# A change to a kernel

A Trainium2 kernel in Tile. Each change is traced through the code before it is run; then its result is given, and at the end why.

## The inputs

From the reference program:

~~~python
D_MODEL = 2048
BATCH = 1
SEQ = 256
DEPTH = 2
CTX_LEN = 256
GRID_W = 64
CHUNK = 128
EPS = 1e-6
A_HEADS = 4
A_DIM = 128
A_WIDTH = A_HEADS * A_DIM
B_HEADS = 8
B_KV_HEADS = 2
HEAD_DIM = 128
B_GROUP = B_HEADS // B_KV_HEADS
B_WIDTH = B_HEADS * HEAD_DIM
B_KV_WIDTH = B_KV_HEADS * HEAD_DIM
WINDOW = 128
ROPE_THETA = 10000.0
ROPE_FREQS = HEAD_DIM // 4
C_GROUPS = 4
C_DIM = 128
C_WIDTH = C_GROUPS * C_DIM
MIX_WIDTH = A_WIDTH + B_WIDTH + C_WIDTH
SPLIT_SIZES = (A_WIDTH, A_WIDTH, A_WIDTH, B_WIDTH, B_KV_WIDTH, B_KV_WIDTH, B_WIDTH, C_WIDTH, C_WIDTH)
IN_COLS = 3 * A_WIDTH + 2 * B_WIDTH + 2 * B_KV_WIDTH + 2 * C_WIDTH
NEG_INF = -1e30
kernel_name = "hybrid_gmlp_swa_fnet_diffusion_trunk"
_drawn_inputs = setup_inputs
def setup_inputs(seed: int = 0) -> dict:
    key = jax.random.key(seed)
    ks = jax.random.split(key, 20)
    nrm = jax.random.normal
    f32 = jnp.float32
    return {
        "x": nrm(ks[0], (BATCH, SEQ, D_MODEL), f32),
        "c": nrm(ks[1], (BATCH, D_MODEL), f32),
        "ctx": nrm(ks[2], (BATCH, CTX_LEN, D_MODEL), f32),
        "c_ctx": nrm(ks[3], (D_MODEL,), f32),
        "w_mod": nrm(ks[4], (DEPTH, D_MODEL, 3 * D_MODEL), f32) * D_MODEL ** -0.5,
        "b_mod": nrm(ks[5], (DEPTH, 3 * D_MODEL), f32) * 0.01,
        "g_pre": 1.0 + 0.01 * nrm(ks[6], (DEPTH, D_MODEL), f32),
        "g_post": 1.0 + 0.01 * nrm(ks[7], (DEPTH, D_MODEL), f32),
        "w_in": nrm(ks[8], (DEPTH, D_MODEL, IN_COLS), f32) * D_MODEL ** -0.5,
        "w_out": nrm(ks[9], (DEPTH, MIX_WIDTH, D_MODEL), f32) * MIX_WIDTH ** -0.5,
        "g_sgu": 1.0 + 0.01 * nrm(ks[10], (DEPTH, A_WIDTH), f32),
        "w_sgu": nrm(ks[11], (DEPTH, A_HEADS, CHUNK, CHUNK), f32) * CHUNK ** -0.5,
        "b_sgu": nrm(ks[12], (DEPTH, A_HEADS, CHUNK), f32) * 0.01,
        "sink": nrm(ks[13], (DEPTH, B_HEADS), f32) * 0.5,
        "w_fourier": nrm(ks[14], (DEPTH, C_GROUPS, C_DIM, C_DIM), f32) * C_DIM ** -0.5,
        "b_fourier": nrm(ks[15], (DEPTH, C_GROUPS, C_DIM), f32) * 0.01,
    }
def setup_inputs(seed=0):
    import zlib
    import numpy as np
    out = dict(_drawn_inputs(seed))
    spreads = {}
    factors = {'b_mod': 3.051,
     'g_pre': 5.301,
     'g_post': 7.411,
     'g_sgu': 8.0,
     'b_sgu': 8.0,
     'sink': 8.0,
     'b_fourier': 8.0}
    for name, (base, spread) in spreads.items():
        noise = np.random.default_rng([zlib.crc32(name.encode()), seed]).standard_normal(out[name].shape)
        drawn = base * np.exp(spread * noise) if base else spread * noise
        out[name] = __import__('jax').numpy.asarray(drawn.astype(out[name].dtype))
    for name, factor in factors.items():
        out[name] = (out[name] * factor).astype(out[name].dtype)
    return out
~~~

## The kernel

This version passes the check below. Parts that the changes do not touch are left out, as marked.

~~~python
from contextlib import ExitStack
import concourse.bass as bass
import concourse.tile as tile
from concourse import mybir
from concourse._compat import with_exitstack
F32 = mybir.dt.float32
F32R = mybir.dt.float32r
BF16 = mybir.dt.bfloat16
AF = mybir.ActivationFunctionType
ALU = mybir.AluOpType
P = 128
D = 2048
KT = D // P
S = 256
T = 2 * S
EPS = 1e-6
SCALE = 128 ** -0.5
NEG = -1e30
ORDER = [0, 1, 2, 3, 12, 13, 14, 15, 4, 5, 6, 7, 8, 9, 10, 11]
PAIRS, ALONE = [0], list(range(KT))
COL = dict(au=0, av=512, ag=1024, q=1536, k=2560, v=2816, bg=3072, cx=4096, cg=4608)
def units():
    u = []
    u += [("av", COL["av"], 512, 4 * i, 4) for i in range(4)]
    u += [("au01", COL["au"], 256, 8 * i, 8) for i in range(2)]
    u += [(f"au{h}", COL["au"] + 128 * h, 128, 0, 16) for h in (2, 3)]
    u += [(f"cx{h}", COL["cx"] + 128 * h, 128, 0, 16) for h in range(4)]
    u += [(f"ag{h}", COL["ag"] + 128 * h, 128, 0, 16) for h in range(4)]
# ... lines 29 to 34 left out
UNITS = units()
UIDX = {}
for _i, _u in enumerate(UNITS):
    UIDX.setdefault(_u[0], []).append(_i)
CONST = [("ident", 128), ("sel", 2), ("selq", 32), ("cos", 256), ("sin", 256), ("cc", 128), ("sc", 128),
# ... lines 40 to 44 left out
NCONST = _o
NFIRST = 162
NKEEP = COFF["m0"][0]
VEC = [("bmod", 48), ("gpre", 16), ("gpost", 16), ("gsgu", 4), ("bf", 4)]
# ... lines 49 to 52 left out
NVEC = _o
@with_exitstack
def trunk_kernel(ctx: ExitStack, tc: tile.TileContext, xT, xhalf, cT, wss, wsl, wmod, win, wout0, wout1, const, vec, rows,
                 wmat, bs, sink, out):
    nc = tc.nc
    V, A, G, PE, DMA = nc.vector, nc.scalar, nc.gpsimd, nc.tensor, nc.sync
    pool = ctx.enter_context(tc.tile_pool(name="sb", bufs=1))
    psum = ctx.enter_context(tc.tile_pool(name="ps", bufs=1, space=bass.MemoryType.PSUM))
    W2K = 7
    cnt = [0]
    def sb(shape, dt, tag, bufs=1):
        cnt[0] += 1
        return pool.tile(shape, dt, tag=tag, bufs=bufs, name=f"{tag}_{cnt[0]}")
    def w2k(shape, dt=F32):
        return sb(shape, dt, "w2k", W2K)
    def mm_ps(name="mm"):
        cnt[0] += 1
        return psum.tile([P, 512], F32, tag="mm", bufs=6, name=f"ps_{name}_{cnt[0]}")
    def ms_ps(name="ms"):
        cnt[0] += 1
        return psum.tile([P, 512], F32, tag="ms", bufs=2, name=f"ps_{name}_{cnt[0]}")
# ... lines 74 to 87 left out
        def __init__(self, n):
            self.n = n
        def __enter__(self):
            self.p = tc.cur_priority
            tc.cur_priority = self.p + self.n
        def __exit__(self, *a):
            tc.cur_priority = self.p
    def cc(name):
        o, w = COFF[name]
        return cst[:, o - P:o - P + w]
    def vc(l, name):
        o, w = VOFF[name]
        return vecs[:, l, o:o + w]
# ... lines 101 to 106 left out
    def mod_cols(l, cb, ps8):
        what, j0 = cb // 4, (cb % 4) * 4
        b = vc(l, "bmod")[:, cb * 4:cb * 4 + 4].unsqueeze(2).to_broadcast([P, 4, 2])
        sl = slice(j0, j0 + 4)
        if what == 0:
            V.tensor_tensor(out=sh[l][:, sl], in0=ps8, in1=b, op=ALU.add)
        else:
            dst = (gs[l] if what == 1 else gg0)[:, sl]
            g = vc(l, "gpre" if what == 1 else "gpost")[:, sl].unsqueeze(2).to_broadcast([P, 4, 2])
            V.scalar_tensor_tensor(out=dst, in0=ps8, scalar=1.0 if what == 1 else 0.0, in1=b,
                                   op0=ALU.add, op1=ALU.add)
            V.tensor_tensor(out=dst, in0=dst, in1=g, op=ALU.mult)
    def mod_start(k0, nk):
        ps = ms_ps("mod")
        n = 2 * P * nk
        for kg in range(4):
            src = wss[PAIRS.index(k0), kg] if nk == 2 else wsl[ALONE.index(k0), kg]
            if nk == 1:
                odd = ("hh14 hl14", "hh15 hl15") if k0 < 8 else ("yo0 yo1", "yo2 yo3")
                tags = (("mraw", "mraw", "macc", "vv"), ("mg", "mgl") + odd)[k0 % 2][kg]
            else:
                tags = " ".join(f"{t}{8 + 2 * kg + i}" for i in range(2) for t in ("hh", "hl"))
            tags = tags.split()
            ws, step = [], 4 // len(tags)
            for kk, tag in zip(range(0, 4, step), tags):
                w = sb([P, step, n], F32, tag, 2 if tag == "mraw" else 1)
                DMA.dma_start(w, src[:, kk:kk + step])
                ws += [w[:, i] for i in range(step)]
            for kk in range(4):
                PE.matmul(ps[32 * kk:32 * kk + 32, 0:n], cpad[:, kg * 4 + kk], ws[kk], start=kg == 0,
                          stop=kg == 3, tile_position=(0, 32 * kk))
            if kg < 3:
                yield
        r = w2k([P, n])
        V.transpose(r, ps[:, 0:n])
        yield
        ps = ms_ps("modc")
        rv = r.rearrange("p (j q c) -> p j q c", q=4, c=32)
        for q in range(4):
            PE.matmul(ps[32 * q:32 * q + 32, 0:4 * nk], cc("selq"), rv[:, :, q, 0:2], start=True, stop=True,
                      tile_position=(0, 32 * q))
        v = ps[:, 0:4 * nk].rearrange("p (j s) -> p j s", s=2)
        sl = slice(k0, k0 + nk)
        bm = vc(0, "bmod")
        def wide(c):
            return c.unsqueeze(2).to_broadcast([P, nk, 2])
        V.scalar_tensor_tensor(out=gs[0][:, sl], in0=v[:, 0:nk], scalar=1.0, in1=wide(bm[:, 16 + k0:16 + k0 + nk]),
                               op0=ALU.add, op1=ALU.add)
        V.tensor_tensor(out=gs[0][:, sl], in0=gs[0][:, sl], in1=wide(vc(0, "gpre")[:, sl]), op=ALU.mult)
        V.tensor_tensor(out=sh[0][:, sl], in0=v[:, nk:2 * nk], in1=wide(bm[:, sl]), op=ALU.add)
    def mod_dve(l, cb, red):
        acc = sb([P, 2, 512], F32, "macc")
        for kg in range(4):
            for kk in range(4):
                if kk % 2 == 0:
                    w = sb([P, 2, 512], F32, "mraw", 2)
                    DMA.dma_start(w, wmod[(cb - 8) if l == 0 else 4 + cb, kg][:, kk:kk + 2])
                for s in range(2):
                    c = cs[:, kg * 4 + kk, s:s + 1]
                    if kg == 0 and kk == 0:
                        V.tensor_scalar(out=acc[:, s], in0=w[:, kk % 2], scalar1=c, scalar2=None, op0=ALU.mult)
                    else:
                        V.scalar_tensor_tensor(out=acc[:, s], in0=w[:, kk % 2], scalar=c, in1=acc[:, s],
                                               op0=ALU.mult, op1=ALU.add)
                if kk % 2 and (kg < 3 or kk < 3):
                    yield
        t = sb([P, 2, 512], F32, "mraw", 2)
        for s in range(2):
            V.transpose(t[:, s], acc[:, s])
            V.tensor_reduce(out=red[:, s], in_=t[:, s].rearrange("p (b j) -> p b j", j=32),
                            axis=mybir.AxisListType.X, op=ALU.add)
        yield
    def mod_four(l, cbs):
        red = sb([P, 4, 2, 16], F32, "red", 2)
        for i, cb in enumerate(cbs):
            yield from mod_dve(l, cb, red[:, i])
        later.add(mod_end(l, cbs, red), 45.0)
    def mod_end(l, cbs, red):
        ps = ms_ps("modc")
        for q in range(4):
            PE.matmul(ps[32 * q:32 * q + 32, 0:32], cc("selq"),
                      red.rearrange("p c s (j q) -> p c s j q", q=4)[:, :, :, :, q], start=True, stop=True,
                      tile_position=(0, 32 * q))
        for i, cb in enumerate(cbs):
            mod_cols(l, cb, ps[:, 8 * i:8 * i + 8].rearrange("p (s j) -> p j s", s=2))
        yield 0.0
    def mod_gate1():
        for c, tag in enumerate(("ctrh", "ctrl", "nstrh", "nstrl")):
            acc = sb([P, 512], F32, tag)
            for kk in range(KT):
                if kk % 2 == 0:
                    w = sb([P, 2, 512], F32, "mraw", 2)
                    DMA.dma_start(w, wmod[12 + c, kk // 4][:, kk % 4:kk % 4 + 2])
                if kk == 0:
                    V.tensor_scalar(out=acc, in0=w[:, 0], scalar1=cs[:, 0, 0:1], scalar2=None, op0=ALU.mult)
                else:
                    V.scalar_tensor_tensor(out=acc, in0=w[:, kk % 2], scalar=cs[:, kk, 0:1], in1=acc,
                                           op0=ALU.mult, op1=ALU.add)
                if kk % 2 and kk < KT - 1:
                    yield
            g1.append(acc)
            yield
    def gate1(c):
        r = [sb([P, 512], F32, tag) for tag in ("ws", "bsb")]
        for i in range(2):
            DMA.dma_start(r[i], rows[None, i, c * 512:(c + 1) * 512].to_broadcast([P, 512]))
        ps = ms_ps("gate")
        PE.matmul(ps, ones, g1[c], start=True, stop=True)
        V.tensor_tensor(out=g1[c], in0=r[0], in1=ps, op=ALU.add)
        V.tensor_tensor(out=g1[c], in0=g1[c], in1=r[1], op=ALU.mult)
    def mod_rest():
        yield from mod_four(0, range(8, 12))
        yield from mod_four(1, range(4, 8))
        yield from mod_four(1, range(0, 4))
        while "acc" not in state:
            yield
        yield from mod_gate1()
    state = {"ctx": [], "phase": "", "owed": 0.0}
    mods = mod_rest()
    LAG = 400
    YF = [5.0, 2.8], [6.0, 5.2]
    RATE = dict(au0=2, cx0=2.2, ag0=2.2, cg0=2.2, k0=2, v0=2, q0=1.8, bg0=2.2, out0=2.8,
                k1=2.5, v1=2.5, q1=1, bg1=0.3, out1=1.4)
    NEAR = [0] * 14 + [1, 2, 3]
    LOADS = [1, 1, 1, 2, 1, 1, 1, 1, 1, 0, 2, 0, 1, 1, 1, 0]
    SPLITS = [1, 1, 1, 2, 0, 1, 0, 2, 1, 1, 0, 2, 0, 1, 1, 1]
    MIDDLE, NEXT = 3, 5
    LOWC = 60
    YT = 3.0
    GATES = {4: 0}, {0: 1}, {0: 2, 14: 3}, {}
    YH = 2.0
    NX, LATE = 4, 6
    YX, YR, YC, YE = 1.0, 0.8, 1.5, 5.0
    YQ, YA, YB = [5.5, 6.0], [10.0, 8.0], [3.8, 4.0]
    def pace():
        state["owed"] += RATE.get(state["phase"], 0.0) / 2
        while state["owed"] >= 1:
            state["owed"] -= 1
            with low(LAG), tc.issue_after(W.last.ins):
                next(mods, None)
    class Later:
        def __init__(self):
            self.now, self.tasks = 0.0, []
        def add(self, gen, delay=0.0):
            self.tasks.append([self.now + delay, gen])
        def step(self, t):
            d = next(t[1], None)
            if d is None:
                self.tasks.remove(t)
            else:
                t[0] = max(t[0], self.now) + d
        def tick(self, dt):
            self.now += dt
            for t in list(self.tasks):
                if t[0] <= self.now:
                    self.step(t)
        def flush(self):
            while self.tasks:
                self.step(min(self.tasks, key=lambda t: t[0]))
    later = Later()
    HELD = 3
    NHI, NLO, NRAW = 4, 4, 3
    TAIL = [(("mraw", 2), ("mraw", 2)), (("macc", 1), ("ws bsb", 1)),
            (("yo8 yo9", 1), ("yo10 yo11", 1)), (("yo12 yo13", 1), ("yo14 yo15", 1))]
    AU2 = [(("hh12 hl12", 1), ("hh13 hl13", 1)), (("yo4 yo5", 1), ("yo6 yo7", 1))]
    BACK = 8
    class Stream:
        AHEAD = 3
        def __init__(self):
            self.src, self.out, self.pos, self.stop = [], [], 0, 0
            self.raws = []
            self.place, self.behind = {}, {}
            for l in range(2):
                def half(name, i, h):
                    return win[l, UIDX[name][i], h]
                for i in range(2):
                    a = [half("av", 2 * i, 0), half("au01", i, 0), half("av", 2 * i, 1),
                         half("av", 2 * i + 1, 0), half("au01", i, 1), half("av", 2 * i + 1, 1)]
                    if l == 0:
                        a.insert(3 - i, half("au2", 0, i))
                        self.place[len(self.src) + 3 - i] = AU2[i]
                    self.src += a
                for i, u in enumerate(UNITS):
                    if u[0] not in ("av", "au01") + ("au2",) * (l == 0):
                        self.src += [win[l, i, 0], win[l, i, 1]]
                if l == 0:
                    self.src += [wout0[j, i] for j in range(KT) for i in range(2)]
                else:
                    self.src += [wout1[c, i] for c in range(4) for i in range(8)]
                if l == 0:
                    n = len(self.src) - 2 * HELD
                    self.place[n] = (("mraw", 2), ("mraw", 2))
                    self.place[n + 1] = (("macc", 1), ("mg", 1))
            for i, tags in enumerate(TAIL):
                self.place[len(self.src) - len(TAIL) + i] = tags
        def load(self):
            r = sb([P, 1024], F32, "raw", NRAW)
            DMA.dma_start(r, self.src[len(self.raws)])
            self.raws.append(r)
        def emitting(self, cut=1024):
            if len(self.raws) == len(self.out):
                self.load()
            n = len(self.out)
            r = self.raws[n]
            tags = self.place.get(n, (("whi", NHI), ("wlo", NLO)))
            hi, lo = ([sb([P, 1024 // len(t[0].split())], F32R, tag, t[1]) for tag in t[0].split()] for t in tags)
            self.out.append((hi, lo))
            cut = min(cut, 1024 // max(len(hi), len(lo)))
            for i in range(0, 1024, cut):
                c = slice(i, i + cut)
                ph, pl = part((hi, lo), c)
                with ExitStack() as after:
                    for i in self.behind.get(n, ()):
                        after.enter_context(tc.issue_after(i.ins))
                    A.copy(ph, r[:, c])
                yield
                self.last = V.tensor_tensor(out=pl, in0=r[:, c], in1=ph.bitcast(F32), op=ALU.subtract)
                yield
        def emit(self):
            for _ in self.emitting():
                pass
        def fetch(self):
            while len(self.out) < min(self.pos + 1 + (NEAR[self.pos] if self.pos < len(NEAR) else self.AHEAD), self.stop or len(self.src)):
                self.emit()
        def next(self):
            self.fetch()
            pace()
            self.pos += 1
            return self.out[self.pos - 1]
    W = Stream()
    def mm3(ps, st, mv, start, stop):
        PE.matmul(ps, st[0], mv[0], start=start, stop=False)
        PE.matmul(ps, st[0], mv[1], start=False, stop=False)
        PE.matmul(ps, st[1], mv[0], start=False, stop=stop)
    def part(w, c):
        def of(t):
            if not isinstance(t, list):
                return t[:, c]
            n = t[0].shape[-1]
            return t[c.start // n][:, c.start % n:c.start % n + c.stop - c.start]
        return of(w[0]), of(w[1])
    split = {}
    def split_into(hi, lo, src):
        A.copy(hi, src)
        V.tensor_tensor(out=lo, in0=src, in1=hi.bitcast(F32), op=ALU.subtract)
        return hi, lo
    def split_of(src, tag):
        n = src.shape[-1]
        return split_into(sb([P, n], F32R, tag + "h"), sb([P, n], F32R, tag + "l"), src)
    def rstd_cols(sums, n, dim):
        t = sb([P, 4], F32, "rs_a", 2)
        V.tensor_scalar(out=t[:, :n], in0=sums, scalar1=1.0 / dim, scalar2=EPS, op0=ALU.mult, op1=ALU.add)
        r = sb([P, 4], F32, "rs_b", 2)
        G.tensor_tensor(out=r[:, :n], in0=t[:, :n], in1=mhalf[:, :n], op=ALU.pow)
        return r
    def col_sums(ps, q, n, start=True, stop=True):
        if start:
            PE.matmul(ps[:, 0:n], ones, zero4[:, 0:n], start=True, stop=False)
        for j in range(n):
            PE.matmul(ps[:, j:j + 1], q[:, j * P:(j + 1) * P], ones[:, 0:1], start=False, stop=stop and j == n - 1)
    wz = sb([P, T], BF16, "join", 2)
    def warm(ps, n):
        for _ in range(n):
            PE.matmul(ps, wz[:, 0:P], wz, start=True, stop=True)
    def bcast(r, n):
        ps = ms_ps("rb")
        for j in range(n):
            PE.matmul(ps[:, j * P:(j + 1) * P], r[:, j:j + 1].to_broadcast([P, P]), ident, start=True, stop=True)
        return ps
    hh = [None] * KT
    hl = [None] * KT
    def new_h(k):
        hh[k] = sb([P, T], F32R, f"hh{k}")
        hl[k] = sb([P, T], F32R, f"hl{k}")
    def h_of(l, k, sl):
        if l == 0:
            return hh[k][:, sl], hl[k][:, sl]
        s, a = sl.start // S, sl.start % S
        t, b = (hh, hl)[s][k], a + sl.stop - sl.start
        return t[:, a:b], t[:, S + a:S + b]
# ... lines 387 to 393 left out
            V.scalar_tensor_tensor(out=t[:, sl], in0=yo[k][:, sl], scalar=gs[l][:, k, s:s + 1],
                                   in1=rb[:, rsl], op0=ALU.mult, op1=ALU.mult)
        for s in streams:
            sl = slice(s * S, (s + 1) * S)
            first = A.activation(h_of(l, k, sl)[0], t[:, sl], AF.Identity, bias=sh[l][:, k, s:s + 1])
        next(iter(between), None)
        for s in streams:
            sl = slice(s * S, (s + 1) * S)
            hi, lo = h_of(l, k, sl)
            last = V.scalar_tensor_tensor(out=lo, in0=t[:, sl], scalar=sh[l][:, k, s:s + 1],
                                          in1=hi.bitcast(F32), op0=ALU.add, op1=ALU.subtract)
        return first, last
    def add_sq(acc, src, sl, first):
        if first:
            A.activation(acc[:, sl], src, AF.Square)
        else:
            q = w2k([P, T])
            A.activation(q[:, sl], src, AF.Square)
            V.tensor_tensor(out=acc[:, sl], in0=acc[:, sl], in1=q[:, sl], op=ALU.add)
    FULL, LAT, CTX = slice(0, T), slice(0, S), slice(S, T)
    PASS = 0.648 / T
    def tunit(n, sl=None):
        sl = slice(0, n) if sl is None else sl
        ps = mm_ps("t")
        for k in range(KT):
            if k % 8 == 0:
                w = W.next()
            c = slice((k % 8) * P, (k % 8 + 1) * P)
            mm3(ps[:, sl], part(w, c), (hh[k][:, sl], hl[k][:, sl]), k == 0, k == KT - 1)
            later.tick(PASS * n)
        return ps
    def mm2(ps, w, h, k):
        PE.matmul(ps, w[0], h, start=k == 0, stop=False)
        PE.matmul(ps[:, 0:S], w[1], h[:, 0:S], start=False, stop=k == KT - 1)
    def joined(ps):
        t = sb([P, S], F32, "join", 2)
        A.copy(t, ps[:, S:T])
        V.tensor_tensor(out=t, in0=t, in1=ps[:, 0:S], op=ALU.add)
        return t
    def tunit1(streams):
        pss = [mm_ps("t") for _ in streams]
        for k in range(KT):
            if k % 8 == 0:
                w = W.next()
            for s, ps in zip(streams, pss):
                mm2(ps, part(w, slice((k % 8) * P, (k % 8 + 1) * P)), (hh, hl)[s][k], k)
                later.tick(PASS * S)
        return [joined(ps) for ps in pss]
    def hold_unit(ws, sl):
        ps = mm_ps("t")
        for k in range(KT):
            c = slice((k % 8) * P, (k % 8 + 1) * P)
            mm3(ps[:, sl], part(ws[k // 8], c), (hh[k][:, sl], hl[k][:, sl]), k == 0, k == KT - 1)
            later.tick(PASS * (sl.stop - sl.start))
        return ps
    blocks = [(k, 2) for k in range(0, 8, 2)] + [(k, 1) for k in range(8, KT)]
    def layer(l):
        last = l == 1
        n = S if last else T
        nt = n // P
        ysl = (lambda k: y1[k] if k < 4 else yo[k][:, S:T]) if last else (lambda k: yo[k])
        y1 = {}
        if last:
            a = sb([P, 4, 256], F32, "macc")
            c = [sb([P, 2, S], F32, f"kt{j}") for j in range(2)]
            for j in range(4):
                y1[j], y1[12 + j] = a[:, j], c[j // 2][:, j % 2]
        ytmp = (lambda k: y1.get(k)) if last else ysl
        av = [mm_ps("av") for _ in range(nt)]
        au = [mm_ps("au") for _ in range(2)] + [ms_ps("au") for _ in range(1 - l)]
        ws_ = {}
        def take(k, which=(0,)):
            for i in which:
                if k % (2, 4, 8)[i] == 0:
                    ws_[i] = W.next()
        def start_av(k, ts):
            avw = ws_[0]
            c = slice((k % 2) * 512, (k % 2 + 1) * 512)
            for t in ts:
                sl = slice(t * P, (t + 1) * P)
                mm3(av[t], h_of(l, k, sl), part(avw, c), k == 0, k == KT - 1)
        def start_au(k, heads=(0, 1, 2)):
            for j in heads[:3 - l]:
                if j == 2:
                    c, auw = slice((k % 8) * P, (k % 8 + 1) * P), ws_[2]
                else:
                    c, auw = slice((k % 4) * 256 + j * P, (k % 4) * 256 + (j + 1) * P), ws_[1]
                if last:
                    mm2(au[j], part(auw, c), hh[k], k)
                else:
                    mm3(au[j], part(auw, c), (hh[k], hl[k]), k == 0, k == KT - 1)
            later.tick(PASS * 512 * nt + PASS * n * 2)
        if l == 0:
            for k in range(KT):
                m = mod_start(k + 1, 1) if k + 1 < KT else iter([None] * 4)
                def mods_next():
                    for _ in range(4):
                        next(m)
                    for _ in range(LOADS[k]):
                        W.load()
                def h_next():
                    todo = SPLITS[k]
                    if k + 1 < KT:
                        list(m)
                        e = W.emitting(512) if todo else iter(())
                        next(e, None)
                        make_h(0, k + 1, rb0, [0, 1], e)
                        list(e)
                        todo -= todo > 0
                    for _ in range(todo):
                        W.emit()
                if k % 2 == 0:
                    take(k)
                if k >= NEXT:
                    mods_next()
                    start_av(k, range(nt))
                    if k == KT - 2:
                        first_stage.close()
                    h_next()
                    if k >= KT - 2:
                        for _ in range(2):
                            with low(LAG), tc.issue_after(W.last.ins):
                                next(mods)
                    take(k, (1, 2))
                    start_au(k)
                elif k == 0:
                    start_av(0, range(nt))
                    mods_next()
                    warm(au[2], 3)
                    h_next()
                    warm(au[2], 6)
                    take(0, (1,))
                    start_au(0, (0, 1))
                elif k < MIDDLE:
                    start_av(k, range(nt))
                    take(k, (1,))
                    start_au(k, (0,))
                    mods_next()
                    start_au(k, (1,))
                    h_next()
                    if k == 2:
                        ws_[2] = W.next()
                        for i in range(k + 1):
                            start_au(i, (2,))
                else:
                    start_av(k, range(nt // 2))
                    mods_next()
                    start_av(k, range(nt // 2, nt))
                    h_next()
                    take(k, (1,))
                    start_au(k)
        for i, (k0, nk) in enumerate(blocks if l else ()):
            for k in range(k0, k0 + nk):
                made = make_h(1, k, rbs[0], [0])
            if i == 0:
                W.behind = {len(W.out): made, len(W.out) + 1: made}
                with tc.issue_after(made[0].ins), tc.issue_after(made[1].ins):
                    state["late"]()
            take(k0, (0, 1))
            start_av(k0, range(nt))
            if nk == 2:
                start_au(k0)
                start_av(k0 + 1, range(nt))
            start_au(k0 + nk - 1)
        if l == 0:
            for k in range(KT):
                yo[k] = sb([P, T], F32, f"yo{k}")
            DMA.dma_start(cst[:, NFIRST - P:], const[:, NFIRST:NKEEP])
            with low(LOWC):
                for name in ("m0", "ct", "nst"):
                    o, w = COFF[name]
                    raw = w2k([P, w])
                    DMA.dma_start(raw, const[:, o:o + w])
                    if w == P:
                        split[name] = sb([P, P], F32R, f"{name}r")
                        A.copy(split[name], raw)
                    else:
                        split[name] = split_of(raw, f"{name}r")
        ws = sb([P, 4, P], F32, "ws")
        DMA.dma_start(ws, wmat[l, 0])
        wf = w2k([P, 4, P])
        DMA.dma_start(wf, wmat[l, 1])
        bsb = sb([P, 4, P], F32, "bsb")
        DMA.dma_start(bsb, bs[l][None].to_broadcast([P, 4, P]))
        skb = sb([P, 8], F32, "skb")
        DMA.dma_start(skb, sink[l][None].to_broadcast([P, 8]))
        nskb = sb([P, 8], F32, "nskb")
        V.tensor_scalar(out=nskb, in0=skb, scalar1=-1.0, scalar2=None, op0=ALU.mult)
        def branch_a():
            vt = [w2k([P, 512]) for _ in range(nt)]
            ss = sb([P, 4], F32, "ss")
            for j in range(len(au)):
                A.activation(ytmp(j), joined(au[j]) if last else au[j], AF.Gelu_apprx_tanh)
            for t in range(nt):
                A.activation(vt[t], av[t], AF.Gelu_apprx_tanh)
            for t in range(nt):
                A.activation(av[t], vt[t], AF.Square, accum_out=ss[:, t:t + 1])
            r = rstd_cols(ss[:, 0:nt], nt, 512)
            for t in range(nt):
                V.tensor_scalar(out=vt[t], in0=vt[t], scalar1=r[:, t:t + 1], scalar2=None, op0=ALU.mult)
            yield 11.0 if l == 0 else 7.0
            for h in range(4):
                ps = ms_ps("mix")
                for t in range(nt):
                    PE.matmul(ps[:, t * P:(t + 1) * P], vt[t][:, h * P:(h + 1) * P], ws[:, h], start=True, stop=True)
                m = w2k([P, nt, P])
                V.scalar_tensor_tensor(out=m, in0=ps[:, 0:n].rearrange("p (t q) -> p t q", q=P),
                                       scalar=vc(l, "gsgu")[:, h:h + 1],
                                       in1=bsb[:, h].unsqueeze(1).to_broadcast([P, nt, P]),
                                       op0=ALU.mult, op1=ALU.add)
                V.tensor_tensor(out=ytmp(h), in0=ytmp(h), in1=m.rearrange("p t q -> p (t q)"), op=ALU.mult)
                yield (4.0 if h == 1 else 2.0) if l == 0 else (7.0 if h == 1 else 2.0)
        mg = sb([P, 4, 2, P], F32R, "mg"), sb([P, 4, 2, P], F32R, "mgl")
        def fourier_mats():
            for j, nm in enumerate(("cc", "sc")):
                ps = ms_ps("mg")
                PE.matmul(ps, cc(nm), wf.rearrange("p g d -> p (g d)"), start=True, stop=True)
                split_into(mg[0][:, :, j], mg[1][:, :, j], ps.rearrange("p (g d) -> p g d", d=P))
            yield 0.0
        def fourier(g, ps):
            e = w2k([P, n // S, 2, P])
            p2 = ps[:, 0:n].rearrange("p (s t) -> p s t", t=S)
            A.copy(e[:, :, :, 0:1], ps[:, 0:n].rearrange("p (s j t) -> p s j t", j=2, t=P)[:, :, :, 0:1])
            back = w2k([P, n // S, P])
            A.copy(back, p2[:, :, P:S])
            for j, op in enumerate((ALU.add, ALU.subtract)):
                V.tensor_tensor(out=e[:, :, j, 1:P], in0=p2[:, :, 1:P], in1=back[:, :, P - 1:0:-1], op=op)
            x = split_into(w2k([P, n], F32R), w2k([P, n], F32R), e.rearrange("p s j t -> p (s j t)"))
            yield YF[l][0]
            z = mm_ps("z")
            mgg = [m[:, g].rearrange("p a b -> p (a b)") for m in mg]
            for s in range(n // S):
                a = ms_ps("f1")
                for j in range(2):
                    t = 2 * s + j
                    mm3(a[:, j * 256:(j + 1) * 256], part(x, slice(t * P, (t + 1) * P)), mgg, True, True)
                a1 = w2k([P, 2, P], F32R), w2k([P, 2, P], F32R)
                split_into(*a1, a.rearrange("p (q d) -> p q d", d=P)[:, 0::3])
                split_into(a1[0][0:1, 1], a1[1][0:1, 1], a[0:1, 256:384])
                yield YF[l][1]
                zs = z[:, s * S:(s + 1) * S]
                for j, nm in enumerate(("ct", "nst")):
                    mm3(zs, [m[:, j] for m in a1], split[nm], j == 0, j == 1)
            A.activation(ytmp(12 + g), z[:, 0:n], AF.Identity, bias=vc(l, "bf")[:, g:g + 1])
        def rope(hi, lo, ps, ctx=None):
# ... lines 639 to 654 left out
        def attention(h, ps):
# ... lines 656 to 660 left out
            for b in range(2):
                s = mm_ps("sc")
                mm3(s, part(q, slice(b * P, (b + 1) * P)), kt[g], True, False)
                mask = (identr, split["m0"]) if b == 0 else (split["m0"], identr)
                PE.matmul(s[:, (1 - b) * P:(2 - b) * P], *mask, start=False, stop=True)
                sc.append((s, T))
                V.tensor_reduce(out=mx[:, b:b + 1], in_=s, axis=mybir.AxisListType.X, op=ALU.max)
            if not last:
                s = mm_ps("scc")
                for b in range(2):
                    mm3(s[:, b * S:(b + 1) * S], part(q, slice(S + b * P, S + (b + 1) * P)),
                        part(kt[g], CTX), True, True)
                sc.append((s, S))
                V.tensor_reduce(out=mx[:, 2:4], in_=s.rearrange("p (b k) -> p b k", k=S),
                                axis=mybir.AxisListType.X, op=ALU.max)
            nm = sb([P, 4], F32, "nm", 2)
            V.tensor_scalar(out=nm[:, :nt], in0=mx[:, :nt], scalar1=-SCALE, scalar2=nskb[:, h:h + 1],
                            op0=ALU.mult, op1=ALU.min)
            es = sb([P, 4], F32, "es", 2)
            A.activation(es[:, :nt], nm[:, :nt], AF.Exp, bias=skb[:, h:h + 1])
            den = sb([P, 4], F32, "den", 2)
            prob = []
            for i, (s, w) in enumerate(sc):
# ... lines 684 to 688 left out
                prob.append(p)
            V.tensor_tensor(out=den[:, :nt], in0=den[:, :nt], in1=es[:, :nt], op=ALU.add)
            V.reciprocal(den[:, :nt], den[:, :nt])
            for i, (s, w) in enumerate(sc):
                for b in range(T // w):
# ... lines 694 to 698 left out
            def pv(half):
                for j in range(2):
                    kk = 2 * half + j
                    dst, kv = (o[:, LAT], kk) if half < 2 else (o[:, CTX], 2 + j)
                    mm3(dst, part(vv, slice(kv * 256 + g * P, kv * 256 + (g + 1) * P)),
                        part(pts[half], slice(j * S, (j + 1) * S)), kk in (0, 4), kk in (3, 5))
# ... lines 705 to 721 left out
        def gate(k, ps):
            assert not last or k < 4 or k in state["ctx"]
            th = w2k([P, n])
            A.activation(th, ps[:, 0:n], AF.Tanh, scale=0.5)
            V.scalar_tensor_tensor(out=th, in0=th, scalar=1.0, in1=ps[:, 0:n], op0=ALU.add, op1=ALU.mult)
            V.scalar_tensor_tensor(out=ysl(k), in0=th, scalar=0.5, in1=ysl(k) if 4 <= k < 12 else ytmp(k), op0=ALU.mult, op1=ALU.mult)
        later.add(branch_a())
        later.add(fourier_mats(), 3.0)
        later.tick(0.0)
        state["phase"] = f"au{l}"
        for h in range(len(au), 4):
            ps = tunit1([0])[0] if last else tunit(n)
            A.activation(ytmp(h), ps[:, 0:n], AF.Gelu_apprx_tanh)
# ... lines 735 to 786 left out
    def o_evac(j, ps, o, acc, streams, first):
        for s in streams:
            sl = slice(s * S, (s + 1) * S)
            A.activation(o[:, sl], ps[:, sl], AF.Copy, scale=gg0[:, j, s:s + 1])
        sl = slice(streams[0] * S, (streams[-1] + 1) * S)
        add_sq(acc, ps[:, sl], sl, first)
    def out_proj():
# ... lines 794 to 799 left out
        held = []
        W.stop = len(W.src) // 2
        state["phase"] = ""
        for j in range(KT - HELD, KT):
            held.append([W.next(), W.next()])
            ps = hold_unit(held[-1], LAT)
            yo[j] = sb([P, T], F32, f"yo{j}")
            o_evac(j, ps, yo[j], acc, [0], False)
        later.add(boundary(acc), 1.0)
        for j in range(KT - HELD, KT):
            ps = hold_unit(held[j - KT + HELD], CTX)
            if j < KT - 1:
                with low(200):
                    o_evac(j, ps, yo[j], acc, [1], False)
        state["late"] = lambda: o_evac(KT - 1, ps, yo[KT - 1], acc, [1], False)
        W.stop = 0
        later.flush()
# ... lines 817 to 819 left out
        def turn():
            for j, tag in enumerate(("vv", "mg", "mgl", "kt0 kt1")):
                tag = tag.split()
                tl = [sb([P, 2 // len(tag), 512], F32, t) for t in tag]
                for t in range(2):
                    x1[j, t] = tl[0][:, t] if len(tl) == 1 else tl[t][:, 0]
                    ps = ms_ps("x1")
                    for i in range(4):
                        PE.transpose(ps[:, i * P:(i + 1) * P], yo[4 * j + i][:, t * P:(t + 1) * P], ident)
                    A.copy(x1[j, t], ps)
                    yield YT
# ... lines 831 to 835 left out
        def products(c, k, t, ps):
            ts = slice(t * P, (t + 1) * P)
            mm3(ps, (hh[k][:, ts], hl[k][:, ts]), part(w[k // 2], slice((k % 2) * 512, (k % 2 + 1) * 512)),
                k == 0, k == KT - 1)
        def evac(c, t, ps):
            gy[c, t] = sb([P, 512], F32, f"yo{2 * c + t}")
            A.activation(w2k([P, 512]), ps, AF.Square, accum_out=sums[:, t, c:c + 1])
            if c < 3:
                V.tensor_tensor(out=gy[c, t], in0=ps, in1=g1[c], op=ALU.mult)
            if c == 2:
                V.tensor_reduce(out=tot[:, t:t + 1], in_=sums[:, t, 0:3], axis=mybir.AxisListType.X, op=ALU.add)
                V.tensor_scalar(out=tot[:, t:t + 1], in0=tot[:, t:t + 1], scalar1=1.0 / D, scalar2=EPS,
                                op0=ALU.mult, op1=ALU.add)
# ... lines 849 to 884 left out
    def rms_of(s, acc, wait):
        ps = ms_ps("rs")
        col_sums(ps, acc, 2)
        r = rstd_cols(ps[:, 0:2], 2, D)
        yield wait
        return bcast(r, 2)[:, 0:S]
    def boundary(acc):
        x0s = []
        def load():
            x0s.append(sb([P, 4, S], F32, "raw", NRAW))
            DMA.dma_start(x0s[-1], xhalf[0, len(x0s) - 1])
        for _ in range(2):
            load()
        r0 = yield from rms_of(0, acc[:, LAT], 2.2)
        cs_ps = mm_ps("rs2")
        pend = []
        for k in range(KT):
            if k in (4, 8):
                load()
            V.tensor_tensor(out=yo[k][:, LAT], in0=yo[k][:, LAT], in1=r0, op=ALU.mult)
            (G if k % 2 else V).tensor_tensor(out=yo[k][:, LAT], in0=yo[k][:, LAT], in1=x0s[k // 4][:, k % 4],
                                              op=ALU.add)
            q = w2k([P, S])
            A.activation(q, yo[k][:, LAT], AF.Square)
            pend.append(q)
            if k % NX == NX - 1:
                yield YX
                for i, q in enumerate(pend):
                    kk = k + 1 - len(pend) + i
                    c = slice(32 * (kk % 4), 32 * (kk % 4) + 32)
                    PE.matmul(cs_ps[c, 0:S], ones[:, 0:32], q, start=kk < 4, stop=kk >= KT - 4,
                              tile_position=(0, 32 * (kk % 4)))
                pend = []
        row = w2k([P, S])
        V.tensor_copy(row, cs_ps[:, 0:S])
        yield YR
        ps = ms_ps("rs")
        for j in range(2):
            PE.matmul(ps[:, j:j + 1], row[:, j * P:(j + 1) * P], cc("sel")[:, 0:1], start=True, stop=True)
        r = rstd_cols(ps[:, 0:2], 2, D)
        yield 2.4
        rb = bcast(r, 2)
        r = sb([P, S], F32, "rbs", 2)
        V.tensor_copy(r, rb[:, 0:S])
        rbs[0] = r
    def boundary_ctx(acc):
        r = sb([P, S], F32, "rbs", 2)
        r0 = yield from rms_of(1, acc[:, CTX], 3.2)
        A.copy(r, r0)
        acc1 = acc[:, CTX]
        for k in range(KT + LATE):
            if k < KT:
                V.tensor_tensor(out=yo[k][:, CTX], in0=yo[k][:, CTX], in1=r, op=ALU.mult)
                G.dma_start(yo[k][:, CTX], xhalf[1, k // 4][:, k % 4], accum_op=ALU.add)
            i = k - LATE
            if i >= 0:
                q = w2k([P, S]) if i else acc1
                A.activation(q, yo[i][:, CTX], AF.Square)
                if i:
                    V.tensor_tensor(out=acc1, in0=acc1, in1=q, op=ALU.add)
            if k % 2:
                yield YC
        yield YE
        r0 = yield from rms_of(1, acc1, 4.0)
        r = sb([P, S], F32, "rbs", 2)
        V.tensor_copy(r, r0)
        for i, k in enumerate([12, 13, 14, 15] + list(range(12))):
            make_h(1, k, r, [1])
            state["ctx"].append(k)
            if i % 2:
                yield YH
    LOWB = 100
    def lowered(gen):
        while True:
            with low(LOWB):
                d = next(gen, None)
            if d is None:
                return
            yield d
    def after_start(l):
        if l == 1:
            later.add(lowered(boundary_ctx(state["acc"])))
    EN = mybir.EngineType
    first_stage = ExitStack()
    with tc.manual_schedule(engines={EN.PE}):
        first_stage.enter_context(tc.manual_schedule(engines={EN.DVE, EN.Activation, EN.SP}))
        DMA.dma_start(ct, cT)
        for k in range(KT):
            DMA.dma_start(yo[k], xT[k])
        raw = w2k([P, NFIRST])
        DMA.dma_start(raw, const[:, 0:NFIRST])
        DMA.dma_start(vecs, vec)
        V.memset(wz, 0.0)
        A.activation(cs, ct, AF.Silu)
        V.tensor_copy(cpad[:, :, 0:2], cs)
        sq, idle = mm_ps("rs2"), mm_ps("idle")
        for k in range(KT):
            q = w2k([P, T])
            A.activation(q, yo[k], AF.Square)
            warm(idle, 1)
            c = slice(32 * (k % 4), 32 * (k % 4) + 32)
            PE.matmul(sq[c], ones[:, 0:32], q, start=k < 4, stop=k >= KT - 4, tile_position=(0, 32 * (k % 4)))
        A.copy(identr, raw[:, 0:P])
        A.copy(cst[:, 0:NFIRST - P], raw[:, P:])
        row = w2k([P, T])
        A.copy(row, sq)
        m = mod_start(0, 1)
        next(m)
        warm(idle, 2)
        ps = ms_ps("rs")
        for j in range(4):
            PE.matmul(ps[:, j:j + 1], row[:, j * P:(j + 1) * P], cc("sel")[:, 0:1], start=True, stop=True)
        r0 = rstd_cols(ps[:, 0:4], 4, D)
        next(m)
        warm(idle, 2)
        rb = bcast(r0, 4)
        rb0 = sb([P, T], F32, "acc")
        A.copy(rb0, rb)
        next(m)
        next(m)
        W.load()
        warm(idle, 3)
        list(m)
        warm(idle, 4)
        e = W.emitting(512)
        next(e)
        make_h(0, 0, rb0, [0, 1], e)
        list(e)
        layer(0)
        state["acc"] = out_proj()
        layer(1)
        finish()
def _consts():
    import numpy as np
    f = np.float32
    t, d = np.arange(S), np.arange(P)
    freqs = (f(10000.0) ** (-np.arange(32, dtype=f) / f(32))).astype(f)
    pos = np.stack([t // 64, t % 64]).astype(f)
    ang = (pos[:, :, None] * freqs).astype(f)
    axis, half, fr = d // 64, (d // 32) % 2, d % 32
    a = ang[axis, :, fr]
    cos, sin = np.cos(a), np.sin(a) * np.where(half == 0, -1.0, 1.0)[:, None]
    i, j = np.arange(P)[:, None], np.arange(P)[None, :]
    m0 = np.where(j <= i, 0.0, NEG)
    w = 2 * np.pi * ((i * j) % P) / P
    u = 2 * np.pi * ((t[:, None] * t[None, :]) % S) / S
    nrm = 1.0 / np.sqrt(S * P)
    ctm, nst = np.cos(u[:P]) * nrm, -np.sin(u[:P]) * nrm
    nst[0] = np.cos(u[P]) * nrm
    sel = np.stack([d % 32 == 0, d % 32 == 1], 1)
    selq = np.where(i % 32 == np.arange(32)[None, :], 1.0, 0.0)
    tab = dict(cos=cos, sin=sin, ident=np.eye(P), m0=m0, cc=np.cos(w), sc=np.sin(w), ct=ctm, nst=nst,
               sel=sel, selq=selq)
    return np.concatenate([tab[n].astype(f) for n, _ in CONST], 1)
def kernel(x, c, ctx, c_ctx, w_mod, b_mod, g_pre, g_post, w_in, w_out, g_sgu, w_sgu, b_sgu, sink,
           w_fourier, b_fourier):
    import numpy as np
    import concourse.bacc as _bacc
    import concourse.tile as _tile
    from concourse import mybir as _mybir
    from concourse.bass_utils import run_bass_kernel_spmd as _run
    A = np.ascontiguousarray
    x, c, ctx, c_ctx, w_mod, b_mod, g_pre, g_post, w_in, w_out, g_sgu, w_sgu, b_sgu, sink, w_fourier, b_fourier = (
        np.asarray(v) for v in (x, c, ctx, c_ctx, w_mod, b_mod, g_pre, g_post, w_in, w_out, g_sgu, w_sgu, b_sgu,
                                sink, w_fourier, b_fourier))
    xs = np.stack([x[0].T, ctx[0].T])
    arrays = {
        "xT": A(np.concatenate([xs[0], xs[1]], 1).reshape(KT, P, T)),
        "xhalf": A(xs.reshape(2, 4, 4, P, S).transpose(0, 1, 3, 2, 4)),
        "cT": A(np.stack([c[0], c_ctx]).reshape(2, KT, P).transpose(2, 1, 0)),
        "wss": A(w_mod[0, :, :2 * D].reshape(4, 4, P, 2, 8, 256)[:, :, :, ::-1, [k // 2 for k in PAIRS]]
                 .transpose(4, 0, 2, 1, 3, 5).reshape(len(PAIRS), 4, P, 4, 512)),
        "wsl": A(w_mod[0, :, :2 * D].reshape(4, 4, P, 2, KT, P)[:, :, :, ::-1, ALONE]
                 .transpose(4, 0, 2, 1, 3, 5).reshape(len(ALONE), 4, P, 4, 256)),
        "wmod": A(w_mod.reshape(2, 4, 4, P, 12, 512).transpose(0, 4, 1, 3, 2, 5).reshape(24, 4, P, 4, 512)[8:]),
        "win": A(np.stack([np.stack([
            w_in[l, k0 * P:(k0 + kn) * P, c0:c0 + w].reshape(kn, P, w).transpose(1, 0, 2)
            .reshape(P, 2, 1024).transpose(1, 0, 2) for _, c0, w, k0, kn in UNITS]) for l in range(2)])),
        "wout0": A(w_out[0].reshape(KT, P, KT, P)[ORDER]
                   .reshape(2, 8, P, KT, P).transpose(3, 0, 2, 1, 4).reshape(KT, 2, P, 1024)),
        "wout1": A(w_out[1].reshape(KT, P, 4, 512)[ORDER]
                   .reshape(8, 2, P, 4, 512).transpose(3, 0, 2, 1, 4).reshape(4, 8, P, 1024)),
        "const": A(_consts()),
        "vec": A(np.concatenate([b_mod.reshape(2, 48, P), g_pre.reshape(2, 16, P), g_post.reshape(2, 16, P),
                                 g_sgu.reshape(2, 4, P), b_fourier], 1).transpose(2, 0, 1)),
        "rows": A(np.stack([b_mod[1, 2 * D:], g_post[1]])),
        "wmat": A(np.stack([w_sgu.transpose(0, 3, 1, 2), w_fourier.transpose(0, 2, 1, 3)], 1)),
        "bs": A(b_sgu),
        "sink": A(sink),
    }
    nc = _bacc.Bacc("TRN2", target_bir_lowering=False, num_devices=1)
    ins, args = {}, []
    for name, a in arrays.items():
        ins[f"in_{name}_dram"] = a
        args.append(nc.dram_tensor(f"in_{name}_dram", a.shape, _mybir.dt.from_np(a.dtype), kind="ExternalInput").ap())
    args.append(nc.dram_tensor("out_0_dram", (S, D), _mybir.dt.from_np(np.dtype("float32")),
# ... lines 1081 to 1087 left out
~~~

## The check

Each version is built for the chip and then run in the instruction-level simulator with its race detector on. The run must end, and the outputs must be finite and agree with the reference within bounds. A version can fail by a data race, a semaphore race, a deadlock, NaN or inf, wrong values, a read of memory that it has not written, or a refusal by the build. The simulator fills memory that was never written with NaN and refuses most reads of bytes that still belong to an earlier tile. Tile gives a tile its slot at its first write; tiles of one tag take their slots in the order in which the code first writes them, while other ready work may be reordered; a deadlock over slots is found when the kernel is built.

## Change 1, to the kernel above

~~~diff
--- before.py
+++ after.py
@@ -230,7 +230,7 @@
     NEAR = [0] * 14 + [1, 2, 3]
     LOADS = [1, 1, 1, 2, 1, 1, 1, 1, 1, 0, 2, 0, 1, 1, 1, 0]
     SPLITS = [1, 1, 1, 2, 0, 1, 0, 2, 1, 1, 0, 2, 0, 1, 1, 1]
-    MIDDLE, NEXT = 3, 5
+    MIDDLE, NEXT = 3, 9
     LOWC = 60
     YT = 3.0
     GATES = {4: 0}, {0: 1}, {0: 2, 14: 3}, {}
@@ -486,10 +486,10 @@
         if l == 0:
             for k in range(KT):
                 m = mod_start(k + 1, 1) if k + 1 < KT else iter([None] * 4)
-                def mods_next():
-                    for _ in range(4):
+                def mods_next(pieces=4, loads=True):
+                    for _ in range(pieces):
                         next(m)
-                    for _ in range(LOADS[k]):
+                    for _ in range(LOADS[k] if loads else 0):
                         W.load()
                 def h_next():
                     todo = SPLITS[k]
@@ -525,12 +525,16 @@
                     take(0, (1,))
                     start_au(0, (0, 1))
                 elif k < MIDDLE:
-                    start_av(k, range(nt))
+                    start_av(k, range(nt // 2))
+                    mods_next(2, False)
+                    start_av(k, range(nt // 2, nt))
+                    mods_next(2)
                     take(k, (1,))
                     start_au(k, (0,))
-                    mods_next()
+                    h_next()
                     start_au(k, (1,))
-                    h_next()
+                    if k == 1:
+                        warm(au[2], 4)
                     if k == 2:
                         ws_[2] = W.next()
                         for i in range(k + 1):
@@ -981,7 +985,8 @@
         for k in range(KT):
             q = w2k([P, T])
             A.activation(q, yo[k], AF.Square)
-            warm(idle, 1)
+            if k % 4 == 0:
+                warm(idle, 6)
             c = slice(32 * (k % 4), 32 * (k % 4) + 32)
             PE.matmul(sq[c], ones[:, 0:32], q, start=k < 4, stop=k >= KT - 4, tile_position=(0, 32 * (k % 4)))
         A.copy(identr, raw[:, 0:P])
~~~

### Trace

1. The diff, in order.
 - `NEXT` goes from 5 to 9: layer-0 trips k = 5..8 move from the `k >= NEXT` branch to the final `else` branch. This touches `ws_`, the weight stream position and the AU2 tags.
 - `mods_next` gets `pieces` and `loads`: it touches the `mod_start` generator and the `raw` tag.
 - The `k < MIDDLE` branch (k = 1, 2) interleaves `start_av` halves with two pieces of modulation, moves `h_next()` ahead of `start_au(k, (1,))`, and adds `warm(au[2], 4)` at k = 1.
 - The opening loop replaces 16 single warms by `warm(idle, 6)` at k = 0, 4, 8, 12.

2. `mods_next` pieces. `mod_start(k0, 1)` yields after kg = 0, 1, 2 and once after the transpose, so four yields. At k = 1, 2 the calls are `mods_next(2, False)` and `mods_next(2)`: four `next(m)` in all. `W.load()` runs `LOADS[k]` times, once, in the second call. `list(m)` in `h_next` then runs the rest. The count is unchanged and no `StopIteration` escapes.

3. Does `warm(au[2], 4)` spoil au head 2? It writes the whole tile with `start=True, stop=True`. The first real write is `start_au(0, (2,))`, called at k = 2, whose `mm3` has `start` true for k == 0. The Trainium skill's PSUM page states that such a first matmul clears the written-bits over the bank and overwrites, and that matmuls complete in program order. The warm values vanish.

4. `h_next()` ahead of `start_au(k, (1,))` at k = 1, 2: the head-1 matmuls read `hh[k]` and `ws_[1]`, both made earlier; the next `h` goes into other tags. At k = 2 `ws_[2] = W.next()` still follows `h_next`. `idle` receives 24 warms in place of 16, all complete groups in its own tile and read by nothing printed. These pieces hold.

5. `NEXT = 9`. The two branches differ in what they take. The old one has `take(k, (1, 2))`; the `else` branch has `take(k, (1,))`. In `take`, entry 2 fires when `k % 8 == 0`. Question: is k = 8 the only trip past 0 that fires it? For k in 9..15, `k % 8` is 1..7, so none fires. With `NEXT = 5` trip 8 ran the old branch; with `NEXT = 9` trip 8 goes to `else`, and `ws_[2] = W.next()` never happens there. The only other fetch of `ws_[2]` is at k == 2.

6. Stream positions by hand. Source list for layer 0: 0 av, 1 au01, 2 av, 3 au2 first half, 4 av, 5 au01, 6 av, 7 av, 8 au01, 9 au2 second half, 10 av, 11 av, 12 au01, 13 av. Consumption now:
 - k = 0: 0, 1; k = 2: 2 and 3; k = 4: 4, 5; k = 6: 6.
 - k = 8: 7, 8, and index 9 is not taken.
 - k = 10: `ws_[0]` becomes index 9, au2 weights in place of av.
 - k = 12: index 10 for av and index 11 for au01; k = 14: index 12 for av.
 Everything after is one half-unit off, and `ws_[2]` remains index 3 for k = 8..15. If the kernel ran, av, au and all later units would be wrong.

7. Does index 3, now read longer, hold a slot something else needs? `self.place[len(self.src) + 3 - i] = AU2[i]` with i = 0 puts it under `AU2[0] = [(("hh12 hl12", 1), ("hh13 hl13", 1))...`: the first entry is the pair for index 3, so hi is two [P, 512] tiles under `hh12`, `hl12`, lo two under `hh13`, `hl13`, each with one buffer. `new_h` uses `f"hh{k}"` and `f"hl{k}"`, also with one buffer. So `hh[12]`, `hl[12]`, `hh[13]`, `hl[13]` take those same slots once index 3 is released.

8. Which of the four tiles is read when? `start_au` for j == 2 uses `c = slice((k % 8) * P, ...)`, and `part` picks `t[c.start // 512]`. For k % 8 in 0..3 it is the `hh12` tile (hi) and `hh13` tile (lo); for 4..7 it is `hl12` and `hl13`. Originally the last reads were at k = 3 and k = 7. Now k = 8..11 read `hh12`/`hh13` again, and k = 12..15 read `hl12`/`hl13` again:
 - k = 11: c = 384..512, tile `hh12`.
 - k = 12: c = 512..640, tile `hl12`, offset 0.
 - k = 15: c = 896..1024, tile `hl12`, offset 384.

9. Follow trip 11. `h_next` calls `make_h(0, 12, ...)`. Part of `make_h` is left out, but its printed end writes `out=lo` from `h_of(0, 12, sl)`, which is `hl[12]`. The `hh12` slot frees after `start_au(11)`, which of the h tiles needs only `hh[11]` and `hl[11]`, so that one can proceed. The `hl12` slot frees only when the index-3 tile has had its last reader, the head-2 matmuls of `start_au(15)`.

10. Is there any schedule that lets `start_au(15)` run first? The tensor engine is under `tc.manual_schedule(engines={EN.PE})`, so its instructions keep program order. In that order `start_av(12)` precedes `start_au(12)` through `start_au(15)`. `start_av(12)` uses `h_of(0, 12, sl)`, a pair including `hl[12]`. So the `hl[12]` write waits for the release after `start_au(15)`; `start_au(15)` waits behind `start_av(12)`; `start_av(12)` waits for `hl[12]`. The tag has one buffer, so no other slot exists. `hl13` closes the same cycle with `start_av(13)`. Extra reordering on the vector or scalar engine cannot break it.

11. Other tags under the shifted reads. `whi` has four slots. Its order is 0, 1, 2, 4, 5, 6, 7, 8, 10, 11, 12, 13, 14, 15; 11 is now read as au01 until `start_au(15)` and 12 as av until `start_av(15)`, which comes first, so index 15 replaces 12. That split is issued at k = 15 after all `make_h` calls and for its slot waits only on `start_av(15)`; it adds no cycle of its own. Index 9 under `yo4`..`yo7` is read at k = 10, 11, earlier than before. Modulation in the middle of trips 5..8 uses the `ms` tiles one after another, beside `au[2]`, and each mod tile ends with its transpose.

12. Weighing. Two faults come from the dropped `take` of entry 2 at k = 8: shifted weights (wrong numbers) and the slot cycle on `hl12`. The cycle is certain on every schedule and is met when the kernel is built, before any value exists. The forecast is a deadlock over slots.

Verdict before the run: it deadlocks (chance of passing: 2 in 100).

### Result

The version deadlocked.

~~~text
DeadlockException: Deadlock detected!
Tile hl12_245_1174 (needed by I-1181, InstTensorScalarPtr from kernel.py::403) is waiting for a slot of tag 'hl12' of pool 'sb' (bufs=1); all of that tag's slots are held by hl12_116_501.
Tile raw_268_1296 (needed by I-1297, InstDMACopy from kernel.py::304) is waiting for a slot of tag 'raw' of pool 'sb' (bufs=3); all of that tag's slots are held by raw_229_1081, raw_230_1083, raw_257_1229.
Tile mraw_292_1413 (needed by I-1414, InstDMACopy from kernel.py::163) is waiting for a slot of tag 'mraw' of pool 'sb' (bufs=2); all of that tag's slots are held by mraw_263_1270, mraw_264_1276.
Tile skb_1259_7201 (needed by I-7202, InstDMACopy from kernel.py::583) is waiting for a slot of tag 'skb' of pool 'sb' (bufs=1); all of that tag's slots are held by skb_325_1510.
If the tiles on a line above must be live at the same time, raise bufs= for their tag or give some of them another tag.
  line 1087, in kernel: with _tile.TileContext(nc) as tc:
~~~

## Trying a fix

Steps 9 and 10 found it: `hl12_245_1174`, needed by I-1181, is `hl[12]`; its holder `hl12_116_501` is the index-3 head-2 tile. The missing take at k = 8 belongs in the final `else`. The `raw`, `mraw` and `skb` lines likely queue behind.

~~~diff
--- before.py
+++ after.py
@@ -545,5 +545,5 @@
                     start_av(k, range(nt // 2, nt))
                     h_next()
-                    take(k, (1,))
+                    take(k, (1, 2))
                     start_au(k)
         for i, (k0, nk) in enumerate(blocks if l else ()):
~~~

In the `else` trips 3 to 8 entry 2 now fires only at k = 8, after entries 0 and 1, so indices 7, 8 and 9 are taken in order. Ten pairs have been emitted by then, one before the loop and nine by `SPLITS`, and `hl12` is last read at k = 7, before `hl[12]` is made in trip 11. Loads and splits keep their counts. The remaining risk is a fault of the new matmul order, hidden so far; the printed slots show none. Chance of passing: 93 in 100.

The patched version passed the check.

The run confirms that fetching entry 2 at k = 8 ends the deadlock and that the values agree in the simulator; the patched version was not run on a chip. It does not test the reordered hunks one by one. The patch cures the fault for the check and gives up no part of the change. `NEXT = 8` would likely also serve, giving up trip 8's split of `start_av`.

## Why change 1 failed

The rule comes from the code and the message: a one-slot tag frees only after its holder's last reader, so where `tc.manual_schedule` keeps the tensor engine in program order, that reader must not stand behind, in that order, a read of the tag's next tile. Before the change `NEXT = 5` sent trip 8 through `take(k, (1, 2))`, which fetched index 9 there and ended the reads of index 3 at trip 7.

On a chip. The build stops while the instructions are being ordered, so no program exists and nothing reaches a chip.

The trace in hindsight. The forecast was right. Steps 5 and 7 to 10 decided it: the lost fetch at k = 8, index 3 living under `hl12`, and the loop through `start_av(12)`. The message shows that the low tile's tag blocks, not `hh12`.

Step 11 is false in "read at k = 10, 11, earlier than before": in the kernel index 9 is fetched at k = 8 and read from trip 8 to 15, so its first read would come later and only its last read earlier. Nothing rests on it.

Step 6's shifted weights were never run, since the failing version stops at the build; the patched version does not have them. Step 9 touched `make_h`, partly left out, but used its printed end.

To carry over. When a threshold moves loop trips to another branch, list every periodic fetch the old branch made on those trips and find it in the new one; where the stale tile shares a one-slot tag with a later tensor, follow its last read against the tensor engine's program order.
